# A change to a kernel

A Trainium2 kernel in Tile for eight cores. Each change is traced through the code before it is run; then its result is given, and at the end why.

## The inputs

From the reference program:

~~~python
D_MODEL = 1024
BATCH = 1
SEQ = 256
DEPTH = 1
D_RNN = 1024
RNN_HEADS = 16
RNN_HEAD_DIM = D_RNN // RNN_HEADS
CONV_WIDTH = 4
LRU_C = 8.0
D_SG = 1024
SG_GROUPS = 8
SG_GROUP_DIM = D_SG // SG_GROUPS
SG_CHUNK = 128
N_EXPERTS = 32
TOP_K = 4
D_EXPERT = 1024
SWIGLU_LIMIT = 7.0
SWIGLU_ALPHA = 1.702
MOE_BLOCK = 256
EPS = 1e-6
N_MOD = 6
IN_SPLITS = (D_RNN, 2 * D_RNN, 2 * D_RNN + D_SG, 2 * D_RNN + 2 * D_SG, 2 * D_RNN + 2 * D_SG + D_MODEL)
D_IN = 2 * D_RNN + 2 * D_SG + 2 * D_MODEL
kernel_name = "hybrid_rglru_gmlp_moe_adaln"
_first_inputs = setup_float32
_narrow_inputs = setup_float32
~~~

The reference program's inputs, by name, type and shape, before any split over the cores:

~~~text
x: bfloat16 [1, 256, 1024]
c: bfloat16 [1, 1024]
ada_w: bfloat16 [1, 1024, 6144]
ada_b: bfloat16 [1, 6144]
norm1_g: bfloat16 [1, 1024]
w_in: bfloat16 [1, 1024, 6144]
conv_w: bfloat16 [1, 4, 1024]
conv_b: bfloat16 [1, 1024]
lru_wa: bfloat16 [1, 16, 64, 64]
lru_ba: bfloat16 [1, 1024]
lru_wx: bfloat16 [1, 16, 64, 64]
lru_bx: bfloat16 [1, 1024]
lru_lam: bfloat16 [1, 1024]
sg_ln_g: bfloat16 [1, 1024]
sg_ln_b: bfloat16 [1, 1024]
sg_ws: bfloat16 [1, 8, 128, 128]
sg_bs: bfloat16 [1, 8, 128]
w_br_rnn: bfloat16 [1, 1024, 1024]
w_br_sg: bfloat16 [1, 1024, 1024]
w_out: bfloat16 [1, 1024, 1024]
norm2_g: bfloat16 [1, 1024]
w_router: bfloat16 [1, 1024, 32]
b_router: bfloat16 [1, 32]
w_gu: bfloat16 [1, 32, 1024, 2048]
b_gu: bfloat16 [1, 32, 2048]
w_down: bfloat16 [1, 32, 1024, 1024]
b_down: bfloat16 [1, 32, 1024]
final_g: bfloat16 [1024]
~~~

## The kernel

This version passes the check below.

~~~python
from concourse import mybir, bass
C3 = ("core_a", "core_b", "hbm")
BF = mybir.dt.bfloat16
F32 = mybir.dt.float32
A = mybir.AluOpType
F = mybir.ActivationFunctionType
EPS = 1e-6
G8 = [list(range(8))]
def input_shard_spec():
    last = (None, C3)
    return {
        "c": last, "ada_w": (None, C3, None),
        "conv_w": (None, None, C3), "conv_b": last, "lru_ba": last, "lru_bx": last, "lru_lam": last,
        "sg_ln_g": last, "sg_ln_b": last,
        "lru_wa": (None, C3, None, None), "lru_wx": (None, C3, None, None),
        "sg_ws": (None, C3, None, None), "sg_bs": (None, C3, None),
        "w_br_rnn": (None, None, C3), "w_br_sg": (None, None, C3), "w_out": (None, None, C3),
        "w_router": (None, C3, None),
        "w_gu": (None, C3, None, None), "b_gu": (None, C3, None),
        "w_down": (None, C3, None, None), "b_down": (None, C3, None),
    }
def kernel(tc, ins, outs):
    nc = tc.nc
    V, S, PE, PL, SY = nc.vector, nc.scalar, nc.tensor, nc.gpsimd, nc.sync
    out = outs[0][0]
    def sync_dep(later, earlier):
        tc.add_manual_dep(later.ins, earlier.ins.name,
                          mybir.DependencyInfo(mybir.DependencyClass.Sync, mybir.DependencyReason.DATA),
                          reason="pace the loads")
    issued = []
    def load(dst, src, depth=3):
        d = SY.dma_start(out=dst, in_=src)
        if len(issued) >= depth:
            sync_dep(d, issued[-depth])
        issued.append(d)
        return d
    def gather(pairs):
        with tc.collective(replica_groups=G8, shared_outs=[d for d, _, _ in pairs], sems=len(pairs)) as cc:
            todo = []
            for (d, s, pat), sem in zip(pairs, cc.sems):
                kind = "rearrange" if pat.startswith("R (S") else "repeat"
                inc = cc.remote_dma_broadcast_einops(d, s, remote_sem=sem, **{kind: pat}, **({"sizes": {"a": 16}} if "a" in pat.replace("R", "") else {}))
                todo.append((sem, inc, d))
            for sem, inc, d in todo:
                cc.wait_inc(sem, inc, acquire=[d])
    with tc.sbuf_pool(name="wts", bufs=1) as wpool, tc.sbuf_pool(name="keep", bufs=1) as kp:
        pid_sp = SY.partition_id()
        pid_v = V.partition_id()
        pid_s = S.partition_id()
        identf = kp.tile([128, 128], F32, name="identf")
        ident = kp.tile([128, 128], BF, name="ident")
        upper = kp.tile([128, 128], BF, name="upper")
        onesb = kp.tile([128, 128], BF, name="onesb")
        onesf = kp.tile([128, 128], F32, name="onesf")
        iota1 = kp.tile([128, 128], F32, name="iota1")
        epsc = kp.tile([128, 1], F32, name="epsc")
        V.memset(epsc[:], EPS)
        V.memset(onesf[:], 1.0)
        V.memset(onesb[:], 1.0)
        PL.affine_select(out=identf[:], in_=onesf[:], pattern=[[-1, 128]], compare_op=A.is_equal, fill=0.0, base=0, channel_multiplier=1)
        V.tensor_copy(out=ident[:], in_=identf[:])
        PL.affine_select(out=upper[:], in_=onesb[:], pattern=[[1, 128]], compare_op=A.is_gt, fill=0.0, base=0, channel_multiplier=-1)
        PL.iota(iota1[:], pattern=[[1, 128]], base=1, channel_multiplier=0, allow_small_or_imprecise_dtypes=True)
        A2 = kp.tile([128, 8], F32, name="A2")
        B2 = kp.tile([128, 8], F32, name="B2")
        own = kp.tile([128, 7], F32, name="own")
        gt2b = kp.tile([128, 1024], F32, name="gt2b")
        bguT = kp.tile([128, 4, 2, 8], F32, name="bguT")
        xres = kp.tile([128, 2, 8, 128], BF, name="xres")
        fgb = kp.tile([128, 256], BF, name="fgb")
        bdn = kp.tile([4, 1024], BF, name="bdn")
        brb = kp.tile([128, 32], BF, name="brb")
        ws2 = kp.tile([128, 32], F32, name="ws2")
        gt1h = kp.tile([128, 1], F32, name="gt1h")
        xTo = kp.tile([128, 256], F32, name="xTo")
        wob = kp.tile([128, 8, 128], BF, name="wob")
        msb = kp.tile([128, 256], BF, name="msb")
        Mall = kp.tile([128, 8, 256], BF, name="Mall")
        L0p = kp.tile([128, 32], F32, name="L0p")
        L0a = kp.tile([128, 8, 32], F32, name="L0a")
        Sel = kp.tile([128, 2, 32], BF, name="Sel")
        Bq = kp.tile([128, 128], F32, name="Bq")
        wtiles = {}
        def load_expert(e, wpool, n):
            for s in range(4):
                for g in range(2):
                    for kh in range(2):
                        t = wpool.tile([128, 4, 256], BF, name="wgu", tag="wgu", bufs=16 * n)
                        c0 = g * 1024 + s * 256
                        load(t[:], ins["w_gu"][0, e, kh * 512:(kh + 1) * 512, c0:c0 + 256].rearrange("(k p) f -> p k f", p=128), 4)
                        wtiles["gu", e, s, g, kh] = t
            for f in range(8):
                t = wpool.tile([128, 1024], BF, name="wdn", tag="wdn", bufs=8 * n)
                load(t[:], ins["w_down"][0, e, f * 128:(f + 1) * 128, :], 4)
                wtiles["dn", e, f] = t
        with tc.sbuf_pool(name="early", bufs=1) as ep, tc.psum_pool(name="ps1", bufs=1) as pp:
            vst = ep.tile([128, 128], BF, name="vst")
            V.memset(vst[:], 0.0)
            x = ep.tile([128, 2, 1024], BF, name="x")
            xj = ep.tile([128, 2, 128], BF, name="xj")
            adaw = ep.tile([128, 6144], BF, name="adaw")
            win = ep.tile([128, 6, 8, 128], BF, name="win")
            wbr = ep.tile([128, 8, 128], BF, name="wbr")
            wbs = ep.tile([128, 8, 128], BF, name="wbs")
            wsl = ep.tile([128, 128], BF, name="wsl")
            lnb = ep.tile([128, 128], BF, name="lnb")
            bsr = ep.tile([1, 128], BF, name="bsr")
            wabd = ep.tile([128, 128], BF, name="wabd")
            wxbd = ep.tile([128, 128], BF, name="wxbd")
            wrj = ep.tile([128, 32], BF, name="wrj")
            bgr = ep.tile([64, 128], BF, name="bgr")
            V.memset(wabd[:], 0.0)
            V.memset(wxbd[:], 0.0)
            S.dma_start(out=vst[64:65, :], in_=ins["c"][:, :])
            S.dma_start(out=x[:], in_=ins["x"][0].rearrange("(b p) d -> p b d", p=128))
            SY.dma_start(out=vst[0:48, :], in_=ins["ada_b"][0].rearrange("(r c) -> r c", c=128))
            for q in range(2):
                load(adaw[:, q * 1024:(q + 1) * 1024], ins["ada_w"][0, :, q * 1024:(q + 1) * 1024])
            PL.dma_start(out=vst[48:56, :], in_=ins["norm1_g"][0].rearrange("(r c) -> r c", c=128))
            PL.dma_start(out=vst[56:64, :], in_=ins["norm2_g"][0].rearrange("(r c) -> r c", c=128))
            PL.dma_start(out=vst[65:69, :], in_=ins["conv_w"][0])
            for i, nm in enumerate(["conv_b", "lru_ba", "lru_bx", "lru_lam", "sg_ln_g"]):
                (S if i % 2 else PL).dma_start(out=vst[69 + i:70 + i, :], in_=ins[nm][:, :])
            for h in range(2):
                PL.dma_start(out=wabd[h * 64:(h + 1) * 64, h * 64:(h + 1) * 64], in_=ins["lru_wa"][0, h])
                PL.dma_start(out=wxbd[h * 64:(h + 1) * 64, h * 64:(h + 1) * 64], in_=ins["lru_wx"][0, h])
            PL.dma_start(out=wsl[:], in_=ins["sg_ws"][0, 0])
            PL.dma_start(out=lnb[:], in_=ins["sg_ln_b"][0:1, :].to_broadcast([128, 128]))
            PL.dma_start(out=bsr[:], in_=ins["sg_bs"][0])
            PL.dma_start(out=wrj[:], in_=ins["w_router"][0])
            PL.dma_start(out=brb[:], in_=ins["b_router"][0:1, :].to_broadcast([128, 32]))
            PL.dma_start(out=bgr[:], in_=ins["b_gu"][0].rearrange("e (f p) -> (e f) p", p=128))
            PL.dma_start(out=bdn[:], in_=ins["b_down"][0])
            for q in range(4):
                PL.dma_start(out=fgb[q * 32:(q + 1) * 32, :], in_=ins["final_g"][q * 256:(q + 1) * 256].unsqueeze(0).to_broadcast([32, 256]))
            wv = ins["w_in"][0].rearrange("(k p) c -> p k c", p=128)
            for s in (0, 3, 1, 2, 4, 5):
                load(win[:, s], wv[:, :, bass.ds(pid_sp * 128 + s * 1024, 128)])
                if s == 3:
                    for q in range(2, 6):
                        load(adaw[:, q * 1024:(q + 1) * 1024], ins["ada_w"][0, :, q * 1024:(q + 1) * 1024])
            load(xj[:], ins["x"][0].rearrange("(b p) d -> p b d", p=128)[:, :, bass.ds(pid_sp * 128, 128)])
            load(wbr[:], ins["w_br_rnn"][0].rearrange("(p k) c -> p k c", k=8))
            load(wbs[:], ins["w_br_sg"][0].rearrange("(p k) c -> p k c", k=8))
            load(wob[:], ins["w_out"][0].rearrange("(p k) c -> p k c", k=8))
            for e in range(2):
                load_expert(e, wpool, 2)
            vps = pp.tile([128, 128], BF, name="vps", tag="sm", bufs=2)
            PE.transpose(vps[:], vst[:], ident[:])
            vT = ep.tile([128, 80], F32, name="vT")
            V.tensor_copy(out=vT[:], in_=vps[:, 0:80])
            g1 = vT[:, 48:56]
            g2 = vT[:, 56:64]
            cw = lambda i: vT[:, 65 + i:66 + i]
            cb, lba, lbx, lam, lng = (vT[:, 69 + i:70 + i] for i in range(5))
            sp = ep.tile([128, 8], F32, name="sp")
            S.activation(sp[:, 0:1], lam, F.Abs)
            S.activation(sp[:, 1:2], sp[:, 0:1], F.Exp, scale=-1.0)
            S.activation(sp[:, 2:3], sp[:, 1:2], F.Ln, bias=1.0)
            ee = sp[:, 1:2]
            V.tensor_scalar(out=sp[:, 3:4], in0=ee, scalar1=-0.25, scalar2=1.0 / 3, op0=A.mult, op1=A.add)
            V.tensor_scalar(out=sp[:, 3:4], in0=sp[:, 3:4], scalar1=ee, scalar2=-0.5, op0=A.mult, op1=A.add)
            V.tensor_scalar(out=sp[:, 3:4], in0=sp[:, 3:4], scalar1=ee, scalar2=1.0, op0=A.mult, op1=A.add)
            V.tensor_scalar(out=sp[:, 3:4], in0=sp[:, 3:4], scalar1=ee, scalar2=None, op0=A.mult)
            V.tensor_scalar(out=sp[:, 4:5], in0=ee, scalar1=1.0 / 64, scalar2=None, op0=A.is_lt)
            V.tensor_tensor(out=sp[:, 3:4], in0=sp[:, 3:4], in1=sp[:, 2:3], op=A.subtract)
            V.scalar_tensor_tensor(out=sp[:, 3:4], in0=sp[:, 3:4], scalar=sp[:, 4:5], in1=sp[:, 2:3], op0=A.mult, op1=A.add)
            V.tensor_scalar(out=sp[:, 5:6], in0=lam, scalar1=-1.0, scalar2=0.0, op0=A.mult, op1=A.max)
            V.tensor_tensor(out=sp[:, 5:6], in0=sp[:, 5:6], in1=sp[:, 3:4], op=A.add)
            lap = ep.tile([128, 4], F32, name="lap")
            V.tensor_scalar(out=lap[:, 0:1], in0=sp[:, 5:6], scalar1=4.0, scalar2=None, op0=A.mult)
            V.tensor_scalar(out=lap[:, 1:2], in0=sp[:, 5:6], scalar1=-4.0, scalar2=None, op0=A.mult)
            V.tensor_scalar(out=lap[:, 2:3], in0=lba, scalar1=0.5, scalar2=None, op0=A.mult)
            V.tensor_scalar(out=lap[:, 3:4], in0=lbx, scalar1=0.5, scalar2=None, op0=A.mult)
            cth = ep.tile([128, 1], F32, name="cth")
            S.activation(cth[:], vT[:, 64:65], F.Exp, scale=-1.0)
            V.tensor_scalar(out=cth[:], in0=cth[:], scalar1=1.0, scalar2=None, op0=A.add)
            V.reciprocal(out=cth[:], in_=cth[:])
            csil = ep.tile([128, 1], BF, name="csil")
            V.tensor_tensor(out=csil[:], in0=cth[:], in1=vT[:, 64:65], op=A.mult)
            modf = ep.tile([128, 56], F32, name="modf")
            def mod_part(lo, hi, nm):
                mp = pp.tile([128, hi - lo], F32, name="mp" + nm, tag="sm", bufs=2)
                for r in range(lo, hi):
                    PE.matmul(mp[:, r - lo:r - lo + 1], lhsT=adaw[:, r * 128:(r + 1) * 128], rhs=csil[:], start=True, stop=True)
                ms = ep.tile([128, hi - lo], F32, name="ms" + nm)
                V.tensor_copy(out=ms[:], in_=mp[:])
                ma = ep.tile([128, 8, hi - lo], F32, name="ma" + nm)
                gather([(ma[:], ms[:], "R p f -> S p R f")])
                V.tensor_reduce(out=modf[:, lo:hi], in_=ma[:].rearrange("p r c -> p c r"), axis=mybir.AxisListType.X, op=A.add)
                V.tensor_tensor(out=modf[:, lo:hi], in0=modf[:, lo:hi], in1=vT[:, lo:hi], op=A.add)
            mod_part(0, 16, "a")
            A1 = ep.tile([128, 8], F32, name="A1")
            V.scalar_tensor_tensor(out=A1[:], in0=modf[:, 8:16], scalar=1.0, in1=g1, op0=A.add, op1=A.mult)
            ss = ep.tile([128, 2], F32, name="ss")
            rs = ep.tile([128, 2], F32, name="rs")
            scr = ep.tile([128, 1024], F32, name="scr")
            for b in range(2):
                S.activation(scr[:], x[:, b], F.Square, accum_out=ss[:, b:b + 1])
            S.activation(rs[:], ss[:], F.Sqrt, scale=1.0 / 1024, bias=epsc[:])
            V.reciprocal(out=rs[:], in_=rs[:])
            xn = ep.tile([128, 2, 1024], BF, name="xn")
            for b in range(2):
                V.tensor_scalar(out=xn[:, b], in0=x[:, b], scalar1=rs[:, b:b + 1], scalar2=None, op0=A.mult)
            hps = pp.tile([128, 8, 256], BF, name="hps", tag="hps")
            for k in range(8):
                for b in range(2):
                    PE.transpose(hps[:, k, b * 128:(b + 1) * 128], xn[:, b, k * 128:(k + 1) * 128], ident[:])
            hT = ep.tile([128, 8, 256], BF, name="hT")
            for k in range(8):
                if k % 2:
                    S.activation(hT[:, k], hps[:, k], F.Identity, scale=A1[:, k:k + 1], bias=modf[:, k:k + 1])
                else:
                    V.tensor_scalar(out=hT[:, k], in0=hps[:, k], scalar1=A1[:, k:k + 1], scalar2=modf[:, k:k + 1], op0=A.mult, op1=A.add)
            def zT(s):
                z = pp.tile([128, 256], F32, name=f"z{s}", tag="z", bufs=4)
                for k in range(8):
                    PE.matmul(z[:], lhsT=win[:, s, k], rhs=hT[:, k], start=k == 0, stop=k == 7)
                return z
            zx = zT(0)
            xp = ep.tile([128, 259], F32, name="xp")
            V.memset(xp[:, 0:3], 0.0)
            S.copy(xp[:, 3:259], zx[:])
            zv = pp.tile([128, 2, 128], F32, name="zv", tag="z", bufs=4)
            for b in range(2):
                for k in range(8):
                    PE.matmul(zv[:, b], lhsT=hT[:, k, b * 128:(b + 1) * 128], rhs=win[:, 3, k], start=k == 0, stop=k == 7)
            vg = ep.tile([128, 2, 128], F32, name="vg")
            st = ep.tile([128, 2, 2], F32, name="st")
            for b in range(2):
                S.activation(vg[:, b], zv[:, b], F.Gelu_apprx_tanh, accum_out=st[:, b, 0:1])
                S.activation(scr[:, 0:128], vg[:, b], F.Square, accum_out=st[:, b, 1:2])
            sta = ep.tile([128, 8, 4], F32, name="sta")
            gather([(sta[:], st[:].rearrange("p b f -> p (b f)"), "R p f -> S p R f")])
            xc = ep.tile([128, 256], F32, name="xc")
            V.tensor_scalar(out=xc[:], in0=xp[:, 3:259], scalar1=cw(3), scalar2=cb, op0=A.mult, op1=A.add)
            for i in range(3):
                V.scalar_tensor_tensor(out=xc[:], in0=xp[:, i:i + 256], scalar=cw(i), in1=xc[:], op0=A.mult, op1=A.add)
            xcb = ep.tile([128, 256], BF, name="xcb")
            V.tensor_copy(out=xcb[:], in_=xc[:])
            pr = pp.tile([128, 256], F32, name="pr", tag="z", bufs=4)
            pi = pp.tile([128, 256], F32, name="pi", tag="z", bufs=4)
            PE.matmul(pr[:], lhsT=wabd[:], rhs=xcb[:], start=True, stop=True)
            PE.matmul(pi[:], lhsT=wxbd[:], rhs=xcb[:], start=True, stop=True)
            thr = ep.tile([128, 256], F32, name="thr")
            thi = ep.tile([128, 256], F32, name="thi")
            S.activation(thr[:], pr[:], F.Tanh, scale=0.5, bias=lap[:, 2:3])
            S.activation(thi[:], pi[:], F.Tanh, scale=0.5, bias=lap[:, 3:4])
            zg = zT(1)
            gg = ep.tile([128, 256], F32, name="gg")
            S.activation(gg[:], zg[:], F.Gelu_apprx_tanh)
            zu = zT(2)
            gu = ep.tile([128, 256], F32, name="gu")
            S.activation(gu[:], zu[:], F.Gelu_apprx_tanh)
            zr = zT(4)
            tg1 = ep.tile([128, 256], F32, name="tg1")
            S.activation(tg1[:], zr[:], F.Tanh, scale=0.5)
            zs = zT(5)
            tg2 = ep.tile([128, 256], F32, name="tg2")
            S.activation(tg2[:], zs[:], F.Tanh, scale=0.5)
            av = ep.tile([128, 256], F32, name="av")
            S.activation(av[:], thr[:], F.Exp, scale=lap[:, 1:2], bias=lap[:, 1:2])
            tl = ep.tile([128, 256], F32, name="tl")
            S.activation(tl[:], thr[:], F.Tanh, scale=lap[:, 0:1], bias=lap[:, 0:1])
            a2 = ep.tile([128, 256], F32, name="a2")
            V.tensor_tensor(out=a2[:], in0=av[:], in1=av[:], op=A.mult)
            V.scalar_tensor_tensor(out=a2[:], in0=a2[:], scalar=1.0, in1=tl[:], op0=A.add, op1=A.mult)
            V.tensor_scalar(out=a2[:], in0=a2[:], scalar1=0.0, scalar2=0.25, op0=A.max, op1=A.mult)
            S.activation(a2[:], a2[:], F.Sqrt)
            V.scalar_tensor_tensor(out=thi[:], in0=thi[:], scalar=1.0, in1=xc[:], op0=A.add, op1=A.mult)
            V.tensor_tensor(out=thi[:], in0=thi[:], in1=a2[:], op=A.mult)
            hs = ep.tile([128, 256], F32, name="hs")
            V.tensor_tensor_scan(out=hs[:], data0=av[:], data1=thi[:], initial=0.0, op0=A.mult, op1=A.add)
            yr = ep.tile([128, 256], BF, name="yr")
            V.tensor_tensor(out=yr[:], in0=hs[:], in1=gg[:], op=A.mult)
            Yr = ep.tile([128, 8, 256], BF, name="Yr")
            Ys = ep.tile([128, 8, 256], BF, name="Ys")
            wsm = ep.tile([128, 128], BF, name="wsm")
            PL.affine_select(out=wsm[:], in_=wsl[:], pattern=[[-1, 128]], compare_op=A.is_ge, fill=0.0, base=0, channel_multiplier=1)
            wtp = pp.tile([128, 128], BF, name="wtp", tag="sm", bufs=2)
            PE.transpose(wtp[:], wsm[:], ident[:])
            wT = ep.tile([128, 128], BF, name="wT")
            V.tensor_copy(out=wT[:], in_=wtp[:])
            o2p = pp.tile([128, 128], F32, name="o2p", tag="sm", bufs=2)
            PE.matmul(o2p[:], lhsT=lnb[:], rhs=wT[:], start=True, stop=False)
            PE.matmul(o2p[:], lhsT=onesb[0:1, :], rhs=bsr[:], start=False, stop=True)
            o2 = ep.tile([128, 128], F32, name="o2")
            V.tensor_copy(out=o2[:], in_=o2p[:])
            sm = ep.tile([128, 4], F32, name="smv")
            V.tensor_reduce(out=sm[:], in_=sta[:].rearrange("p r c -> p c r"), axis=mybir.AxisListType.X, op=A.add)
            V.tensor_scalar(out=sm[:], in0=sm[:], scalar1=1.0 / 1024, scalar2=None, op0=A.mult)
            smv = sm[:].rearrange("p (b f) -> p b f", f=2)
            var = ep.tile([128, 2], F32, name="var")
            V.tensor_tensor(out=var[:], in0=smv[:, :, 0], in1=smv[:, :, 0], op=A.mult)
            V.tensor_tensor(out=var[:], in0=smv[:, :, 1], in1=var[:], op=A.subtract)
            V.tensor_scalar(out=var[:], in0=var[:], scalar1=0.0, scalar2=None, op0=A.max)
            S.activation(var[:], var[:], F.Sqrt, bias=epsc[:])
            V.reciprocal(out=var[:], in_=var[:])
            vn = ep.tile([128, 2, 128], BF, name="vn")
            for b in range(2):
                V.tensor_scalar(out=vn[:, b], in0=vg[:, b], scalar1=sm[:, 2 * b:2 * b + 1], scalar2=var[:, b:b + 1], op0=A.subtract, op1=A.mult)
            svp = pp.tile([128, 2, 128], F32, name="svp", tag="z", bufs=4)
            ys = ep.tile([128, 256], BF, name="ys")
            yst = ep.tile([128, 2, 128], F32, name="yst")
            for b in range(2):
                PE.matmul(svp[:, b], lhsT=vn[:, b], rhs=wT[:], start=True, stop=True)
            for b in range(2):
                V.scalar_tensor_tensor(out=yst[:, b], in0=svp[:, b], scalar=lng, in1=o2[:], op0=A.mult, op1=A.add)
            V.tensor_tensor(out=ys[:], in0=yst[:].rearrange("p b t -> p (b t)"), in1=gu[:], op=A.mult)
            gather([(Ys[:], ys[:], "R (a b) t -> S (R a) b t")])
            gather([(Yr[:], yr[:], "R (a b) t -> S (R a) b t")])
            mod_part(16, 48, "b")
            V.tensor_copy(out=modf[:, 48:56], in_=g2)
            V.tensor_copy(out=own[:], in_=modf[:].rearrange("p (s k) -> p s k", k=8)[:, :, bass.ds(pid_v, 1)].rearrange("p s k -> p (s k)"))
            V.scalar_tensor_tensor(out=A2[:], in0=modf[:, 32:40], scalar=1.0, in1=g2, op0=A.add, op1=A.mult)
            V.tensor_copy(out=B2[:], in_=modf[:, 24:32])
            V.tensor_scalar(out=gt1h[:], in0=own[:, 2:3], scalar1=0.5, scalar2=None, op0=A.mult)
            A2o = ep.tile([128, 1], F32, name="A2o")
            V.scalar_tensor_tensor(out=A2o[:], in0=own[:, 4:5], scalar=1.0, in1=own[:, 6:7], op0=A.add, op1=A.mult)
            wrf = ep.tile([128, 32], F32, name="wrf")
            V.tensor_copy(out=wrf[:], in_=wrj[:])
            V.tensor_scalar(out=ws2[:], in0=wrj[:], scalar1=A2o[:], scalar2=None, op0=A.mult)
            shb = ep.tile([128, 128], F32, name="shb")
            V.tensor_scalar(out=shb[:], in0=onesf[:], scalar1=own[:, 3:4], scalar2=None, op0=A.mult)
            l0ps = pp.tile([128, 32], F32, name="l0ps", tag="sm", bufs=2)
            PE.matmul(l0ps[:], lhsT=shb[:], rhs=wrf[:], start=True, stop=True)
            V.tensor_copy(out=L0p[:], in_=l0ps[:])
            xtp = pp.tile([128, 2, 128], BF, name="xtp", tag="sm", bufs=2)
            for b in range(2):
                PE.transpose(xtp[:, b], xj[:, b], ident[:])
            V.tensor_copy(out=xTo[:], in_=xtp[:].rearrange("p b t -> p (b t)"))
            dg = ep.tile([128, 128], F32, name="dg", bufs=2)
            for k in range(8):
                dg = ep.tile([128, 128], F32, name="dg", tag="dg", bufs=2)
                V.tensor_scalar(out=dg[:], in0=identf[:], scalar1=modf[:, 40 + k:41 + k], scalar2=None, op0=A.mult)
                gp = pp.tile([128, 128], F32, name="gp", tag="sm", bufs=2)
                PE.matmul(gp[:], lhsT=onesf[:], rhs=dg[:], start=True, stop=True)
                S.copy(gt2b[:, k * 128:(k + 1) * 128], gp[:])
            V.tensor_tensor(out=bdn[:], in0=bdn[:], in1=gt2b[0:4, :], op=A.mult)
            bgp = pp.tile([128, 64], BF, name="bgp", tag="sm", bufs=2)
            PE.transpose(bgp[:], bgr[:], ident[0:64, 0:64])
            V.tensor_copy(out=bguT[:].rearrange("p e g f -> p (e g f)"), in_=bgp[:])
            V.tensor_scalar(out=bguT[:, :, 1, :], in0=bguT[:, :, 1, :], scalar1=1.0, scalar2=None, op0=A.add)
            V.memset(xres[:], 0.0)
            V.memset(Sel[:], 0.0)
            for b in range(2):
                with nc.allow_low_precision("zeros and ones"):
                    V.tensor_reduce(out=Sel[:, b, b * 16:(b + 1) * 16], in_=identf[:].rearrange("p (r a) -> p a r", a=16), axis=mybir.AxisListType.X, op=A.add)
            bq1 = ep.tile([128, 32], F32, name="bq1")
            V.tensor_reduce(out=bq1[:], in_=identf[:].rearrange("p (q m) -> p m q", m=32), axis=mybir.AxisListType.X, op=A.add)
            for q in range(4):
                V.tensor_copy(out=Bq[:, q * 32:(q + 1) * 32], in_=bq1[:])
            p1 = pp.tile([128, 256], F32, name="p1", tag="z", bufs=4)
            p2 = pp.tile([128, 256], F32, name="p2", tag="z", bufs=4)
            for k in range(8):
                PE.matmul(p2[:], lhsT=wbs[:, k], rhs=Ys[:, k], start=k == 0, stop=k == 7)
            for k in range(8):
                PE.matmul(p1[:], lhsT=wbr[:, k], rhs=Yr[:, k], start=k == 0, stop=k == 7)
            m1 = ep.tile([128, 256], F32, name="m1")
            m2 = ep.tile([128, 256], F32, name="m2")
            V.scalar_tensor_tensor(out=m2[:], in0=tg2[:], scalar=1.0, in1=p2[:], op0=A.add, op1=A.mult)
            V.scalar_tensor_tensor(out=m1[:], in0=tg1[:], scalar=1.0, in1=p1[:], op0=A.add, op1=A.mult)
            V.tensor_tensor(out=msb[:], in0=m1[:], in1=m2[:], op=A.add)
            gather([(L0a[:], L0p[:], "R p f -> S p R f"), (Mall[:], msb[:], "R (a b) t -> S (R a) b t")])
        with tc.sbuf_pool(name="wts2", bufs=1, reuse_waits="tile") as wpool2, tc.sbuf_pool(name="late", bufs=1, reuse_waits="tile") as lp:
            load_expert(2, wpool2, 1)
            load_expert(3, wpool, 2)
            xh = lp.tile([128, 2, 8, 128], BF, name="xh", tag="xh")
            P1 = lp.tile([128, 2, 4, 128], BF, name="P1")
            PTw = lp.tile([128, 4, 2, 128], BF, name="PTw")
            wjT = lp.tile([4, 2, 128], BF, name="wjT")
            with tc.psum_pool(name="ps2", bufs=1) as pp:
                mx = pp.tile([128, 256], F32, name="mx", tag="m")
                for k in range(8):
                    PE.matmul(mx[:], lhsT=wob[:, k], rhs=Mall[:, k], start=k == 0, stop=k == 7)
                x1T = lp.tile([128, 2, 8, 16], F32, name="x1T")
                for b in range(2):
                    V.scalar_tensor_tensor(out=x1T[:, b].rearrange("d s a -> d a s"), in0=mx[:, b * 128:(b + 1) * 128].rearrange("d (a s) -> d a s", s=8),
                                           scalar=gt1h[:], in1=xTo[:, b * 128:(b + 1) * 128].rearrange("d (a s) -> d a s", s=8), op0=A.mult, op1=A.add)
                lpp = pp.tile([128, 2, 32], F32, name="lpp", tag="lpp")
                xpp = pp.tile([128, 2, 128], F32, name="xpp", tag="xpp")
                pl = lp.tile([128, 2, 33], F32, name="pl")
                x1o = lp.tile([128, 2, 128], BF, name="x1o")
                sq = lp.tile([128, 128], F32, name="sq")
                for b in range(2):
                    xv = x1T[:, b].rearrange("d s a -> d (s a)")
                    PE.matmul(lpp[:, b], lhsT=xv, rhs=ws2[:], start=True, stop=True)
                    PE.transpose(xpp[:, b], xv, identf[:])
                for b in range(2):
                    S.activation(sq[:], xpp[:, b], F.Square, accum_out=pl[:, b, 32:33])
                V.tensor_copy(out=pl[:, :, 0:32], in_=lpp[:])
                V.tensor_copy(out=x1o[:], in_=xpp[:])
                plA = lp.tile([128, 8, 66], F32, name="plA", tag="xg", bufs=2)
                x1A = lp.tile([128, 8, 2, 128], BF, name="x1A", tag="x1A")
                gather([(plA[:], pl[:].rearrange("p b f -> p (b f)"), "R p f -> S p R f"),
                        (x1A[:].rearrange("p r b d -> p r (b d)"), x1o[:].rearrange("p b d -> p (b d)"), "R p f -> S p R f")])
                V.tensor_copy(out=xres[:, :, bass.ds(pid_v, 1), :], in_=x1o[:].unsqueeze(2))
                L0 = lp.tile([128, 32], F32, name="L0")
                V.tensor_reduce(out=L0[:], in_=L0a[:].rearrange("p r c -> p c r"), axis=mybir.AxisListType.X, op=A.add)
                V.tensor_tensor(out=L0[:], in0=L0[:], in1=brb[:], op=A.add)
                Ls = lp.tile([128, 2, 33], F32, name="Ls")
                V.tensor_reduce(out=Ls[:].rearrange("p b f -> p (b f)"), in_=plA[:].rearrange("p r c -> p c r"), axis=mybir.AxisListType.X, op=A.add)
                rs2 = lp.tile([128, 2], F32, name="rs2")
                S.activation(rs2[:], Ls[:, :, 32], F.Sqrt, scale=1.0 / 1024, bias=epsc[:])
                V.reciprocal(out=rs2[:], in_=rs2[:])
                lg = lp.tile([128, 2, 32], F32, name="lg")
                t8 = lp.tile([128, 2, 8], F32, name="t8")
                nv1 = lp.tile([128, 2], F32, name="nv1")
                ex = lp.tile([128, 2, 32], F32, name="ex")
                mk = lp.tile([128, 2, 32], BF, name="mk")
                sw = lp.tile([128, 2], F32, name="sw")
                for b in range(2):
                    V.scalar_tensor_tensor(out=lg[:, b], in0=Ls[:, b, 0:32], scalar=rs2[:, b:b + 1], in1=L0[:], op0=A.mult, op1=A.add)
                    V.max(out=t8[:, b], in_=lg[:, b])
                V.tensor_scalar(out=nv1[:], in0=t8[:, :, 0], scalar1=-1.0, scalar2=None, op0=A.mult)
                for b in range(2):
                    V.tensor_scalar(out=mk[:, b], in0=lg[:, b], scalar1=t8[:, b, 3:4], scalar2=None, op0=A.is_ge)
                    S.activation(ex[:, b], lg[:, b], F.Exp, bias=nv1[:, b:b + 1])
                for b in range(2):
                    V.scalar_tensor_tensor(out=ex[:, b], in0=lg[:, b], scalar=t8[:, b, 3:4], in1=ex[:, b], op0=A.is_ge, op1=A.mult, accum_out=sw[:, b:b + 1])
                V.reciprocal(out=sw[:], in_=sw[:])
                mj = lp.tile([128, 2, 4], BF, name="mj")
                wj = lp.tile([128, 2, 4], F32, name="wj")
                V.tensor_copy(out=mj[:], in_=mk[:, :, bass.ds(pid_v * 4, 4)])
                V.tensor_copy(out=wj[:], in_=ex[:, :, bass.ds(pid_v * 4, 4)])
                pos = pp.tile([128, 2, 4], F32, name="pos", tag="pos")
                PE.matmul(pos[:, 0], lhsT=upper[:], rhs=mj[:, 0], start=True, stop=True)
                PE.matmul(pos[:, 1], lhsT=upper[:], rhs=mj[:, 1], start=True, stop=False)
                PE.matmul(pos[:, 1], lhsT=onesb[:], rhs=mj[:, 0], start=False, stop=True)
                posm = lp.tile([128, 2, 4], F32, name="posm")
                V.scalar_tensor_tensor(out=posm[:], in0=pos[:], scalar=1.0, in1=mj[:], op0=A.add, op1=A.mult)
                for e in range(4):
                    for b in range(2):
                        V.tensor_scalar(out=P1[:, b, e], in0=iota1[:], scalar1=posm[:, b, e:e + 1], scalar2=None, op0=A.is_equal)
                for b in range(2):
                    V.tensor_scalar(out=xh[:, b], in0=x1A[:, :, b], scalar1=rs2[:, b:b + 1], scalar2=None, op0=A.mult)
                wjb = lp.tile([128, 2, 4], F32, name="wjb")
                for b in range(2):
                    V.tensor_scalar(out=wjb[:, b], in0=wj[:, b], scalar1=sw[:, b:b + 1], scalar2=None, op0=A.mult)
                wjh = lp.tile([128, 2, 4], F32, name="wjh")
                V.tensor_scalar(out=wjh[:], in0=wjb[:], scalar1=0.5, scalar2=None, op0=A.mult)
                Pw = lp.tile([128, 2, 4, 128], BF, name="Pw", tag="ye", bufs=2)
                for e in range(4):
                    for b in range(2):
                        V.tensor_scalar(out=Pw[:, b, e], in0=iota1[:], scalar1=posm[:, b, e:e + 1], scalar2=wjh[:, b, e:e + 1], op0=A.is_equal, op1=A.mult)
                wtp2 = pp.tile([4, 2, 128], F32, name="wtp2", tag="wtp2")
                for b in range(2):
                    PE.transpose(wtp2[:, b], wjb[:, b], identf[:])
                V.tensor_copy(out=wjT[:], in_=wtp2[:])
                for e in range(4):
                    tp = pp.tile([128, 2, 128], BF, name="tp", tag="tp", bufs=2)
                    for b in range(2):
                        PE.transpose(tp[:, b], Pw[:, b, e], ident[:])
                    S.copy(PTw[:, e], tp[:])
            with tc.psum_pool(name="ps3", bufs=1, reuse_waits="tile") as pp:
                Y = [[pp.tile([128, 512], F32, name=f"Y{b}{h}") for h in range(2)] for b in range(2)]
                xrf = xres[:].rearrange("p b r d -> p b (r d)")
                for b in range(2):
                    for h in range(2):
                        PE.matmul(Y[b][h][:], lhsT=ident[:], rhs=xrf[:, b, h * 512:(h + 1) * 512], start=True, stop=False)
                        PE.matmul(Y[b][h][:], lhsT=wjT[:, b], rhs=bdn[:, h * 512:(h + 1) * 512], start=False, stop=False)
                for e in range(4):
                    xps = pp.tile([128, 8, 128], F32, name="xps", tag="big")
                    for k in range(8):
                        for b in range(2):
                            PE.matmul(xps[:, k], lhsT=xh[:, b, k], rhs=P1[:, b, e], start=b == 0, stop=b == 1)
                    xg = lp.tile([128, 8, 128], BF, name="xg", tag="xg", bufs=2)
                    for k in range(8):
                        if k % 2:
                            S.activation(xg[:, k], xps[:, k], F.Identity, scale=A2[:, k:k + 1], bias=B2[:, k:k + 1])
                        else:
                            V.tensor_scalar(out=xg[:, k], in0=xps[:, k], scalar1=A2[:, k:k + 1], scalar2=B2[:, k:k + 1], op0=A.mult, op1=A.add)
                    act = lp.tile([128, 8, 128], BF, name="act", tag="act", bufs=2)
                    for s in range(4):
                        gp = pp.tile([128, 2, 2, 128], F32, name="gup", tag="gup", bufs=2)
                        for g in range(2):
                            for j in range(2):
                                for k in range(8):
                                    PE.matmul(gp[:, g, j], lhsT=wtiles["gu", e, s, g, k // 4][:, k % 4, j * 128:(j + 1) * 128], rhs=xg[:, k], start=k == 0, stop=k == 7)
                        gs = lp.tile([128, 2, 2, 128], F32, name="gs", tag="gs", bufs=2)
                        for g in range(2):
                            for j in range(2):
                                V.tensor_scalar(out=gs[:, g, j], in0=gp[:, g, j], scalar1=bguT[:, e, g, 2 * s + j:2 * s + j + 1], scalar2=7.0 + g, op0=A.add, op1=A.min)
                        th = lp.tile([128, 2, 128], F32, name="th", tag="th", bufs=2)
                        S.activation(th[:], gs[:, 0], F.Tanh, scale=0.851)
                        V.scalar_tensor_tensor(out=th[:], in0=th[:], scalar=1.0, in1=gs[:, 0], op0=A.add, op1=A.mult)
                        V.scalar_tensor_tensor(out=act[:, 2 * s:2 * s + 2], in0=gs[:, 1], scalar=-6.0, in1=th[:], op0=A.max, op1=A.mult)
                    dp = pp.tile([128, 2, 512], F32, name="dp", tag="big")
                    for f in range(8):
                        for h in range(2):
                            PE.matmul(dp[:, h], lhsT=act[:, f], rhs=wtiles["dn", e, f][:, h * 512:(h + 1) * 512], start=f == 0, stop=f == 7)
                    ye = lp.tile([128, 2, 512], BF, name="ye", tag="ye", bufs=2)
                    for h in range(2):
                        V.tensor_tensor(out=ye[:, h], in0=dp[:, h], in1=gt2b[:, h * 512:(h + 1) * 512], op=A.mult)
                    for h in range(2):
                        for b in range(2):
                            PE.matmul(Y[b][h][:], lhsT=PTw[:, e, b], rhs=ye[:, h], start=False, stop=e == 3)
                ysb = lp.tile([128, 2, 2, 512], BF, name="ysb")
                for h in range(2):
                    V.tensor_copy(out=ysb[:, 0, h], in_=Y[0][h][:])
                    S.copy(ysb[:, 1, h], Y[1][h][:])
                rcv = lp.tile([128, 2, 1024], BF, name="rcv", tag="x1A")
                gather([(rcv[:].rearrange("p b d -> p (b d)"), ysb[:].rearrange("p b h d -> p (b h d)"), "R (S a) f -> S (R a) f")])
                fin = pp.tile([128, 256], F32, name="fin", tag="big")
                for q in range(4):
                    for b in range(2):
                        PE.matmul(fin[q * 32:(q + 1) * 32, :], lhsT=Sel[:, b], rhs=rcv[:, b, q * 256:(q + 1) * 256], start=b == 0, stop=b == 1, tile_position=(0, q * 32))
                fss = lp.tile([128, 2], F32, name="fss")
                fsq = lp.tile([128, 256], F32, name="fsq")
                S.activation(fsq[:], fin[:], F.Square, scale=1.0 / 32, accum_out=fss[:, 0:1])
                frp = pp.tile([128, 1], F32, name="frp", tag="gup", bufs=2)
                PE.matmul(frp[:], lhsT=Bq[:], rhs=fss[:, 0:1], start=True, stop=True)
                S.activation(fss[:, 1:2], frp[:], F.Sqrt, bias=epsc[:])
                V.reciprocal(out=fss[:, 1:2], in_=fss[:, 1:2])
                fo = lp.tile([128, 256], BF, name="fo")
                V.scalar_tensor_tensor(out=fo[:], in0=fin[:], scalar=fss[:, 1:2], in1=fgb[:], op0=A.mult, op1=A.mult)
                fall = lp.tile([128, 8, 256], BF, name="fall", tag="xh")
                gather([(fall[:], fo[:], "R p f -> S p R f")])
                ov = out.rearrange("(m r) (q c) -> q m r c", r=8, q=4)
                for q in range(4):
                    (SY if q % 2 else S).dma_start(out=ov[q], in_=fall[q * 32:(q + 1) * 32])
~~~

## The check

Each version is built for the chip and then run in the instruction-level simulator with its race detector on. The run must end, and the outputs must be finite and agree with the reference within bounds. A version can fail by a data race, a semaphore race, a deadlock, NaN or inf, wrong values, a read of memory that it has not written, or a refusal by the build. The simulator fills memory that was never written with NaN and refuses most reads of bytes that still belong to an earlier tile. Tile gives a tile its slot at its first write; tiles of one tag take their slots in the order in which the code first writes them, while other ready work may be reordered; a deadlock over slots is found when the kernel is built.

## Change 1, to the kernel above

~~~diff
--- before.py
+++ after.py
@@ -1,3 +1,4 @@
+from contextlib import ExitStack
 from concourse import mybir, bass
 C3 = ("core_a", "core_b", "hbm")
 BF = mybir.dt.bfloat16
@@ -34,16 +35,28 @@
             sync_dep(d, issued[-depth])
         issued.append(d)
         return d
+    coll = {}
     def gather(pairs):
-        with tc.collective(replica_groups=G8, shared_outs=[d for d, _, _ in pairs], sems=len(pairs)) as cc:
-            todo = []
-            for (d, s, pat), sem in zip(pairs, cc.sems):
-                kind = "rearrange" if pat.startswith("R (S") else "repeat"
-                inc = cc.remote_dma_broadcast_einops(d, s, remote_sem=sem, **{kind: pat}, **({"sizes": {"a": 16}} if "a" in pat.replace("R", "") else {}))
-                todo.append((sem, inc, d))
-            for sem, inc, d in todo:
-                cc.wait_inc(sem, inc, acquire=[d])
-    with tc.sbuf_pool(name="wts", bufs=1) as wpool, tc.sbuf_pool(name="keep", bufs=1) as kp:
+        cc = coll["cc"]
+        for d, s, pat in pairs:
+            sem = cc.sems[coll["n"]]
+            coll["n"] += 1
+            kind = "rearrange" if pat.startswith("R (S") else "repeat"
+            inc = cc.remote_dma_broadcast_einops(d, s, remote_sem=sem, **{kind: pat}, **({"sizes": {"a": 16}} if "a" in pat.replace("R", "") else {}))
+            cc.wait_inc(sem, inc, acquire=[d])
+    with ExitStack() as es:
+        wpool = es.enter_context(tc.sbuf_pool(name="wts", bufs=1))
+        kp = es.enter_context(tc.sbuf_pool(name="keep", bufs=1))
+        maa = kp.tile([128, 8, 16], F32, name="maa")
+        mab = kp.tile([128, 8, 32], F32, name="mab")
+        sta = kp.tile([128, 8, 4], F32, name="sta")
+        L0a = kp.tile([128, 8, 32], F32, name="L0a")
+        plA = kp.tile([128, 8, 66], F32, name="plA")
+        R1 = kp.tile([128, 8, 256], BF, name="R1")
+        R2 = kp.tile([128, 8, 256], BF, name="R2")
+        R3 = kp.tile([128, 8, 256], BF, name="R3")
+        coll["cc"] = es.enter_context(tc.collective(replica_groups=G8, sems=11, shared_outs=[t[:] for t in (maa, mab, sta, L0a, plA, R1, R2, R3)]))
+        coll["n"] = 0
         pid_sp = SY.partition_id()
         pid_v = V.partition_id()
         pid_s = S.partition_id()
@@ -64,7 +77,7 @@
         A2 = kp.tile([128, 8], F32, name="A2")
         B2 = kp.tile([128, 8], F32, name="B2")
         own = kp.tile([128, 7], F32, name="own")
-        gt2b = kp.tile([128, 1024], F32, name="gt2b")
+        gt2b = kp.tile([128, 1024], BF, name="gt2b")
         bguT = kp.tile([128, 4, 2, 8], F32, name="bguT")
         xres = kp.tile([128, 2, 8, 128], BF, name="xres")
         fgb = kp.tile([128, 256], BF, name="fgb")
@@ -72,12 +85,10 @@
         brb = kp.tile([128, 32], BF, name="brb")
         ws2 = kp.tile([128, 32], F32, name="ws2")
         gt1h = kp.tile([128, 1], F32, name="gt1h")
-        xTo = kp.tile([128, 256], F32, name="xTo")
+        xTo = kp.tile([128, 256], BF, name="xTo")
         wob = kp.tile([128, 8, 128], BF, name="wob")
         msb = kp.tile([128, 256], BF, name="msb")
-        Mall = kp.tile([128, 8, 256], BF, name="Mall")
         L0p = kp.tile([128, 32], F32, name="L0p")
-        L0a = kp.tile([128, 8, 32], F32, name="L0a")
         Sel = kp.tile([128, 2, 32], BF, name="Sel")
         Bq = kp.tile([128, 128], F32, name="Bq")
         wtiles = {}
@@ -179,17 +190,16 @@
             csil = ep.tile([128, 1], BF, name="csil")
             V.tensor_tensor(out=csil[:], in0=cth[:], in1=vT[:, 64:65], op=A.mult)
             modf = ep.tile([128, 56], F32, name="modf")
-            def mod_part(lo, hi, nm):
+            def mod_part(lo, hi, nm, ma):
                 mp = pp.tile([128, hi - lo], F32, name="mp" + nm, tag="sm", bufs=2)
                 for r in range(lo, hi):
                     PE.matmul(mp[:, r - lo:r - lo + 1], lhsT=adaw[:, r * 128:(r + 1) * 128], rhs=csil[:], start=True, stop=True)
                 ms = ep.tile([128, hi - lo], F32, name="ms" + nm)
                 V.tensor_copy(out=ms[:], in_=mp[:])
-                ma = ep.tile([128, 8, hi - lo], F32, name="ma" + nm)
                 gather([(ma[:], ms[:], "R p f -> S p R f")])
                 V.tensor_reduce(out=modf[:, lo:hi], in_=ma[:].rearrange("p r c -> p c r"), axis=mybir.AxisListType.X, op=A.add)
                 V.tensor_tensor(out=modf[:, lo:hi], in0=modf[:, lo:hi], in1=vT[:, lo:hi], op=A.add)
-            mod_part(0, 16, "a")
+            mod_part(0, 16, "a", maa)
             A1 = ep.tile([128, 8], F32, name="A1")
             V.scalar_tensor_tensor(out=A1[:], in0=modf[:, 8:16], scalar=1.0, in1=g1, op0=A.add, op1=A.mult)
             ss = ep.tile([128, 2], F32, name="ss")
@@ -230,7 +240,6 @@
             for b in range(2):
                 S.activation(vg[:, b], zv[:, b], F.Gelu_apprx_tanh, accum_out=st[:, b, 0:1])
                 S.activation(scr[:, 0:128], vg[:, b], F.Square, accum_out=st[:, b, 1:2])
-            sta = ep.tile([128, 8, 4], F32, name="sta")
             gather([(sta[:], st[:].rearrange("p b f -> p (b f)"), "R p f -> S p R f")])
             xc = ep.tile([128, 256], F32, name="xc")
             V.tensor_scalar(out=xc[:], in0=xp[:, 3:259], scalar1=cw(3), scalar2=cb, op0=A.mult, op1=A.add)
@@ -273,8 +282,7 @@
             V.tensor_tensor_scan(out=hs[:], data0=av[:], data1=thi[:], initial=0.0, op0=A.mult, op1=A.add)
             yr = ep.tile([128, 256], BF, name="yr")
             V.tensor_tensor(out=yr[:], in0=hs[:], in1=gg[:], op=A.mult)
-            Yr = ep.tile([128, 8, 256], BF, name="Yr")
-            Ys = ep.tile([128, 8, 256], BF, name="Ys")
+            Yr, Ys = R2, R1
             wsm = ep.tile([128, 128], BF, name="wsm")
             PL.affine_select(out=wsm[:], in_=wsl[:], pattern=[[-1, 128]], compare_op=A.is_ge, fill=0.0, base=0, channel_multiplier=1)
             wtp = pp.tile([128, 128], BF, name="wtp", tag="sm", bufs=2)
@@ -309,7 +317,7 @@
             V.tensor_tensor(out=ys[:], in0=yst[:].rearrange("p b t -> p (b t)"), in1=gu[:], op=A.mult)
             gather([(Ys[:], ys[:], "R (a b) t -> S (R a) b t")])
             gather([(Yr[:], yr[:], "R (a b) t -> S (R a) b t")])
-            mod_part(16, 48, "b")
+            mod_part(16, 48, "b", mab)
             V.tensor_copy(out=modf[:, 48:56], in_=g2)
             V.tensor_copy(out=own[:], in_=modf[:].rearrange("p (s k) -> p s k", k=8)[:, :, bass.ds(pid_v, 1)].rearrange("p s k -> p (s k)"))
             V.scalar_tensor_tensor(out=A2[:], in0=modf[:, 32:40], scalar=1.0, in1=g2, op0=A.add, op1=A.mult)
@@ -361,7 +369,7 @@
             V.scalar_tensor_tensor(out=m2[:], in0=tg2[:], scalar=1.0, in1=p2[:], op0=A.add, op1=A.mult)
             V.scalar_tensor_tensor(out=m1[:], in0=tg1[:], scalar=1.0, in1=p1[:], op0=A.add, op1=A.mult)
             V.tensor_tensor(out=msb[:], in0=m1[:], in1=m2[:], op=A.add)
-            gather([(L0a[:], L0p[:], "R p f -> S p R f"), (Mall[:], msb[:], "R (a b) t -> S (R a) b t")])
+            gather([(L0a[:], L0p[:], "R p f -> S p R f"), (R3[:], msb[:], "R (a b) t -> S (R a) b t")])
         with tc.sbuf_pool(name="wts2", bufs=1, reuse_waits="tile") as wpool2, tc.sbuf_pool(name="late", bufs=1, reuse_waits="tile") as lp:
             load_expert(2, wpool2, 1)
             load_expert(3, wpool, 2)
@@ -372,7 +380,7 @@
             with tc.psum_pool(name="ps2", bufs=1) as pp:
                 mx = pp.tile([128, 256], F32, name="mx", tag="m")
                 for k in range(8):
-                    PE.matmul(mx[:], lhsT=wob[:, k], rhs=Mall[:, k], start=k == 0, stop=k == 7)
+                    PE.matmul(mx[:], lhsT=wob[:, k], rhs=R3[:, k], start=k == 0, stop=k == 7)
                 x1T = lp.tile([128, 2, 8, 16], F32, name="x1T")
                 for b in range(2):
                     V.scalar_tensor_tensor(out=x1T[:, b].rearrange("d s a -> d a s"), in0=mx[:, b * 128:(b + 1) * 128].rearrange("d (a s) -> d a s", s=8),
@@ -390,10 +398,9 @@
                     S.activation(sq[:], xpp[:, b], F.Square, accum_out=pl[:, b, 32:33])
                 V.tensor_copy(out=pl[:, :, 0:32], in_=lpp[:])
                 V.tensor_copy(out=x1o[:], in_=xpp[:])
-                plA = lp.tile([128, 8, 66], F32, name="plA", tag="xg", bufs=2)
-                x1A = lp.tile([128, 8, 2, 128], BF, name="x1A", tag="x1A")
+                x1A = R1[:].rearrange("p r (b d) -> p r b d", b=2)
                 gather([(plA[:], pl[:].rearrange("p b f -> p (b f)"), "R p f -> S p R f"),
-                        (x1A[:].rearrange("p r b d -> p r (b d)"), x1o[:].rearrange("p b d -> p (b d)"), "R p f -> S p R f")])
+                        (R1[:], x1o[:].rearrange("p b d -> p (b d)"), "R p f -> S p R f")])
                 V.tensor_copy(out=xres[:, :, bass.ds(pid_v, 1), :], in_=x1o[:].unsqueeze(2))
                 L0 = lp.tile([128, 32], F32, name="L0")
                 V.tensor_reduce(out=L0[:], in_=L0a[:].rearrange("p r c -> p c r"), axis=mybir.AxisListType.X, op=A.add)
@@ -433,7 +440,7 @@
                     for b in range(2):
                         V.tensor_scalar(out=P1[:, b, e], in0=iota1[:], scalar1=posm[:, b, e:e + 1], scalar2=None, op0=A.is_equal)
                 for b in range(2):
-                    V.tensor_scalar(out=xh[:, b], in0=x1A[:, :, b], scalar1=rs2[:, b:b + 1], scalar2=None, op0=A.mult)
+                    V.tensor_scalar(out=xh[:, b], in0=x1A[:, :, b, :], scalar1=rs2[:, b:b + 1], scalar2=None, op0=A.mult)
                 wjb = lp.tile([128, 2, 4], F32, name="wjb")
                 for b in range(2):
                     V.tensor_scalar(out=wjb[:, b], in0=wj[:, b], scalar1=sw[:, b:b + 1], scalar2=None, op0=A.mult)
@@ -495,12 +502,12 @@
                     for h in range(2):
                         for b in range(2):
                             PE.matmul(Y[b][h][:], lhsT=PTw[:, e, b], rhs=ye[:, h], start=False, stop=e == 3)
-                ysb = lp.tile([128, 2, 2, 512], BF, name="ysb")
+                ysb = lp.tile([128, 2, 2, 512], BF, name="ysb", tag="xh")
                 for h in range(2):
                     V.tensor_copy(out=ysb[:, 0, h], in_=Y[0][h][:])
                     S.copy(ysb[:, 1, h], Y[1][h][:])
-                rcv = lp.tile([128, 2, 1024], BF, name="rcv", tag="x1A")
-                gather([(rcv[:].rearrange("p b d -> p (b d)"), ysb[:].rearrange("p b h d -> p (b h d)"), "R (S a) f -> S (R a) f")])
+                rcv = R2[:].rearrange("p (b x) y -> p b (x y)", b=2)
+                gather([(R2[:].rearrange("p x y -> p (x y)"), ysb[:].rearrange("p b h d -> p (b h d)"), "R (S a) f -> S (R a) f")])
                 fin = pp.tile([128, 256], F32, name="fin", tag="big")
                 for q in range(4):
                     for b in range(2):
@@ -514,8 +521,7 @@
                 V.reciprocal(out=fss[:, 1:2], in_=fss[:, 1:2])
                 fo = lp.tile([128, 256], BF, name="fo")
                 V.scalar_tensor_tensor(out=fo[:], in0=fin[:], scalar=fss[:, 1:2], in1=fgb[:], op0=A.mult, op1=A.mult)
-                fall = lp.tile([128, 8, 256], BF, name="fall", tag="xh")
-                gather([(fall[:], fo[:], "R p f -> S p R f")])
+                gather([(R3[:], fo[:], "R p f -> S p R f")])
                 ov = out.rearrange("(m r) (q c) -> q m r c", r=8, q=4)
                 for q in range(4):
-                    (SY if q % 2 else S).dma_start(out=ov[q], in_=fall[q * 32:(q + 1) * 32])
+                    (SY if q % 2 else S).dma_start(out=ov[q], in_=R3[q * 32:(q + 1) * 32])
~~~

### Trace

**Step 1. The diff, hunk by hunk.**
- The import of `ExitStack` touches no buffer.
- `gather` no longer opens a collective. It takes `cc.sems[coll["n"]]`, broadcasts and waits pair by pair.
- The pools and one collective with `sems=11` enter an `ExitStack`. Eight `kp` tiles (`maa, mab, sta, L0a, plA, R1, R2, R3`) are its shared outputs.
- `gt2b` and `xTo` become BF. `Mall` and the old `L0a` leave `kp`.
- `mod_part` takes its receive tile as an argument.
- `sta`, `Yr` and `Ys` leave `ep`. `Yr, Ys = R2, R1`.
- `R3` replaces `Mall`.
- `plA` leaves tag `xg`, and tag `x1A` goes. `x1A` becomes a view of `R1`.
- `ysb` takes tag `xh`.
- `rcv` becomes a view of `R2`, and `fall` becomes `R3`.

**Step 2. Semaphore count.** The gathers in code order are: mod a uses index 0, sta 1, Ys 2, Yr 3, mod b 4, L0a 5, R3 (msb) 6, plA 7, R1 (x1o) 8, R2 (ysb) 9, R3 (fo) 10. That is eleven uses of eleven semaphores. No semaphore is awaited twice or cleared in the printed lines, so an increment of one exchange cannot meet the wait of another.

**Step 3. Can the pairwise waits deadlock?** For the pair of `L0a` and `R3`, each core now sends L0p, waits on semaphore 5, then sends msb and waits on semaphore 6. Every core runs the same program, and the L0p send precedes its own wait on all eight. The wait on 5 needs only `L0p`, which comes from `shb` and `wrf` and needs nothing from exchange 6. The wait on 7 needs only `pl`. No cycle of waits appears.

**Step 4. What the removed collectives carried.** Each old collective was opened just before its send, with its own destinations. Now the single collective opens before any compute. For `maa, mab, sta, L0a, plA`, each written by one exchange only, nothing local reads the bytes earlier. Three tiles are written twice: R1 (Ys, then x1o), R2 (Yr, then ysb) and R3 (msb, then fo). The question is whether a fast peer can write the second content while this core still reads the first.

**Step 5. R1.** The first content is read by `PE.matmul(p2[:], lhsT=wbs[:, k], rhs=Ys[:, k], ...)` for k = 0 to 7. `p2` feeds `m2`, `m2` feeds `msb`, and `msb` is the source of exchange 6. A peer's second write sends `x1o`, copied from `xpp`, transposed from `x1T`, computed from `mx`. That accumulates `rhs=R3[:, k]` over all 128 partitions, so it includes the 16-partition strip this core sent. The peer therefore cannot send x1o before this core's eight reads of Ys are complete. The line `for k in range(8): PE.matmul(mx[:], ...)` closes R1 on every schedule.

**Step 6. R2 and R3.** Yr is read into `p1`, then `m1`, then `msb`. A peer's `ysb` comes after its `Y`, whose first matmul uses `xres`, filled from `x1o`, again after its `mx`. R2 is ordered by the same chain. R3 as `Mall` is read by this core's `mx`. A peer's `fo` needs `fin`, which reads `rcv` over all partitions, including the strip from this core's `ysb`. This core's `ysb` depends on its own `xres`, hence on its own `mx`. So R3's second write follows the last read of the first content.

Locally, the `acquire` waits for new content come after the old readers by the same dependencies. New readers stand behind `cc.wait_inc(sem, inc, acquire=[d])`.

**Step 7. Source tiles in `ep`.** `ms`, `st`, `ys`, `yr` lie in a pool that closes while the collective is still open, and `wts2` and `late` then reuse those bytes. Would a send still be reading `yr`? Tile releases a tile only after all its accessors. How this collective reports send completion is not in the printed lines, so nothing is concluded against the code here.

**Step 8. Shapes.**
- `R1` is [128, 8, 256]. For Ys, a = 16 and b = 8 give (8·16, 8, 256). For x1o, "R p f -> S p R f" with f = 256 gives (128, 8, 256).
- `x1A` splits 256 into b = 2 and d = 128, so `x1A[:, :, b, :]` is [128, 8, 128], matching `xh[:, b]`.
- `rcv` views (2·4, 256) as (2, 1024). The flat offset b·1024 + h·512 + d matches `ysb`'s order.
- `R3` for fo is (128, 8, 256), and `R3[q * 32:(q + 1) * 32]` has `ov[q]`'s order m, r, c.

**Step 9. Tag `xh`.** `xh` is 2·8·128·2 = 4096 B and `ysb` is 2·2·512·2 = 4096 B, in one slot. The last reader of `xh` is the `xps` matmul of e = 3. `ysb` is first written from `Y` after `stop=e == 3`, which depends on that `xps`. Release precedes the need, with no cycle.

**Step 10. Dtypes.** `xTo` holds transposed BF data, so narrowing loses nothing. `gt2b` in BF rounds a gate by at most about 2⁻⁸ of its value. Its product goes into BF `ye` and `bdn`, both rounded anyway. ScalarE writes it to SBUF, and VectorE reads it beside one PSUM operand, which is legal. No low-precision reduction is added.

**Step 11. Space per partition, with 32 B padding.** `wts` is 32·2048 + 16·2048 = 98304. `kp` is 15456 for the older tiles plus 17088 for the new and moved ones (512 + 1024 + 128 + 1024 + 2112 + 12288), so 32544. `wts2` is 49152.

`late`:
- `xh`, `P1`, `PTw` and `wjT` (512) make 8704.
- `x1T` through `wjh` make 3712.
- `ye`, `xg`, `act` and `gs` at 4096 each, with `th` at 2048, make 18432.
- `fss`, `fsq` and `fo` make 1568.
- The sum is 32416.

The total is 98304 + 32544 + 49152 + 32416 = 212416 B. The Trainium skill's SBUF page leaves about 208 KiB, or 212992 B, after the descriptor scratch. The margin is 576 B. With `gt2b` and `xTo` still F32 it would have been 214976 and over. The early phase loses 9856 in `ep` and gains 9408 in `kp`, so it shrinks.

**Step 12. Names.** `L0a`, `sta` and `plA` are each defined once. `Mall`, `fall` and the old `ma` have no remaining reader. The exit order closes the collective before `kp`.

**Step 13. Forecast.** No traced place leads to a failure. The riskiest new access is a peer's x1o write into R1 with no fresh handshake. The `mx` loop over `R3` closes it, because x1o cannot exist before every core's msb. What remains is the 576 B margin and the unseen handling of sends under one long collective. A pass is expected.

Verdict before the run: it passes the check (chance of passing: 76 in 100).

### Result

The version passed the check.

## Why change 1 passed

A near version was refused by the build:

~~~text
ValueError: Not enough space for pool "late" with 35.65625 kb per partition, max_allocated=0 in MemoryType.SB. There was 29.5625 kb per partition left
Pool allocated at kernel.py:427
~~~

From that version to this one:

~~~diff
--- before.py
+++ after.py
@@ -78,5 +78,5 @@
         B2 = kp.tile([128, 8], F32, name="B2")
         own = kp.tile([128, 7], F32, name="own")
-        gt2b = kp.tile([128, 1024], F32, name="gt2b")
+        gt2b = kp.tile([128, 1024], BF, name="gt2b")
         bguT = kp.tile([128, 4, 2, 8], F32, name="bguT")
         xres = kp.tile([128, 2, 8, 128], BF, name="xres")
@@ -86,5 +86,5 @@
         ws2 = kp.tile([128, 32], F32, name="ws2")
         gt1h = kp.tile([128, 1], F32, name="gt1h")
-        xTo = kp.tile([128, 256], F32, name="xTo")
+        xTo = kp.tile([128, 256], BF, name="xTo")
         wob = kp.tile([128, 8, 128], BF, name="wob")
         msb = kp.tile([128, 256], BF, name="msb")
@@ -503,5 +503,5 @@
                         for b in range(2):
                             PE.matmul(Y[b][h][:], lhsT=PTw[:, e, b], rhs=ye[:, h], start=False, stop=e == 3)
-                ysb = lp.tile([128, 2, 2, 512], BF, name="ysb")
+                ysb = lp.tile([128, 2, 2, 512], BF, name="ysb", tag="xh")
                 for h in range(2):
                     V.tensor_copy(out=ysb[:, 0, h], in_=Y[0][h][:])
~~~

Space in SBUF is where the change could most easily have broken. It keeps `maa`, `mab`, `sta`, `L0a`, `plA`, `R1`, `R2` and `R3` in `kp` throughout, so they still stand when `late` opens beside `wts` and `wts2`. The message states the rule: a pool's size must fit what is left per partition. The near version asks 35.65625 KiB (36512 B) and 29.5625 KiB (30272 B) is left, so it is short by 6240 B.

The three differing edits return 6656 B. `gt2b` in BF frees 2048 B and `xTo` in BF 512 B, which raises what is left to 32832 B. `tag="xh"` on `ysb` lets it share the 4096 B slot of `xh` and lowers `late` to 32416 B. The fit has 416 B to spare, so by this count no one of the three could be dropped (not run separately).

The other risk is a peer rewriting `R1`, `R2` or `R3` too early. The code's data flow orders this. `rhs=R3[:, k]` in the `mx` loop needs every core's `msb`, which is made after that core's reads of `Ys` and `Yr`. `fo` in turn needs every core's `ysb`, which follows that core's `mx`.

On a chip. No chip run of this version is shown, and a pass in the simulator leaves that open.

The trace in hindsight. The forecast was right. Steps 5, 6, 9 and 11 decided it: order of rewrites, the shared `xh` slot, and the byte sum. Step 11's "The margin is 576 B", repeated in step 13, is false: 29.5625 KiB left plus 2560 B freed is 32832 B, less 32416 B is 416 B. By the trace's own pool sums, the builder had 160 B less than the 212992 B taken from the skill page's approximate figure. Step 1's "broadcasts and waits pair by pair" and step 3's "sends L0p, waits on semaphore 5, then sends msb" are false: `cc.wait_inc` executes nothing by default, and later accesses of `acquire=[d]` wait. Step 7 left send completion open; the pass settles, for the simulator, that the sources in `ep` were safe.

To carry over. When receive tiles move into a pool that lives to the end, add up every pool open at the tightest moment in bytes, and check that each rewritten tile's next sender depends on data that every core makes only after its last read.
